# A change to a kernel

A Trainium2 kernel in raw Bass. Each change is traced through the code before it is run; then its result is given, and at the end why.

## The inputs

From the reference program:

~~~python
D_MODEL = 1024
BATCH = 1
SEQ = 1024
DEPTH = 2
N_MIX = 2
N_RWKV = (DEPTH + 1) // 2
N_ATTN = DEPTH // 2
N_VRES = max(N_RWKV - 1, 0)
RWKV_HEAD = 64
RWKV_HEADS = D_MODEL // RWKV_HEAD
DECAY_LORA = 64
ICLR_LORA = 64
VRES_LORA = 32
GATE_LORA = 128
GN_EPS = 64e-5
HEAD_DIM = 64
N_Q_HEADS = D_MODEL // HEAD_DIM
N_KV_HEADS = 4
GROUP = N_Q_HEADS // N_KV_HEADS
QKV_DIM = (N_Q_HEADS + 2 * N_KV_HEADS) * HEAD_DIM
WINDOW = 128
BLOCK = 128
ROPE_THETA = 500000.0
ROPE_DIM = HEAD_DIM // 4
D_FF = ((8 * D_MODEL // 3 + 255) // 256) * 256
RMS_EPS = 1e-6
kernel_name = "hybrid_rwkv7_swa_sink_swiglu_sandwich"
_drawn_inputs = setup_inputs
def setup_inputs(seed: int = 0) -> dict:
    key = jax.random.key(seed)
    ks = iter(jax.random.split(key, 40))
    D, H, N = D_MODEL, RWKV_HEADS, RWKV_HEAD
    nrm = lambda shape, scale: scale * jax.random.normal(next(ks), shape, jnp.float32)
    return {
        "x": nrm((BATCH, SEQ, D), 1.0),
        "norm_g": 1.0 + nrm((DEPTH, 4, D), 0.05),
        "rwkv_x_mix": jax.random.uniform(next(ks), (N_RWKV, 6, D), jnp.float32),
        "rwkv_w_rkv": nrm((N_RWKV, 3, D, D), D ** -0.5),
        "rwkv_w0": jax.random.uniform(next(ks), (N_RWKV, D), jnp.float32, -6.5, -1.5),
        "rwkv_w1": nrm((N_RWKV, D, DECAY_LORA), D ** -0.5),
        "rwkv_w2": nrm((N_RWKV, DECAY_LORA, D), 0.1 * DECAY_LORA ** -0.5),
        "rwkv_a0": nrm((N_RWKV, D), 0.1),
        "rwkv_a1": nrm((N_RWKV, D, ICLR_LORA), D ** -0.5),
        "rwkv_a2": nrm((N_RWKV, ICLR_LORA, D), 0.5 * ICLR_LORA ** -0.5),
        "rwkv_v0": 1.0 + nrm((N_VRES, D), 0.1),
        "rwkv_v1": nrm((N_VRES, D, VRES_LORA), D ** -0.5),
        "rwkv_v2": nrm((N_VRES, VRES_LORA, D), 0.5 * VRES_LORA ** -0.5),
        "rwkv_g1": nrm((N_RWKV, D, GATE_LORA), D ** -0.5),
        "rwkv_g2": nrm((N_RWKV, GATE_LORA, D), GATE_LORA ** -0.5),
        "rwkv_k_k": 0.85 + nrm((N_RWKV, D), 0.05),
        "rwkv_k_a": 1.0 + nrm((N_RWKV, D), 0.05),
        "rwkv_r_k": -0.04 + nrm((N_RWKV, H, N), 0.05),
        "rwkv_lnx_w": 1.0 + nrm((N_RWKV, D), 0.05),
        "rwkv_lnx_b": nrm((N_RWKV, D), 0.02),
        "rwkv_w_o": nrm((N_RWKV, D, D), D ** -0.5),
        "attn_w_qkv": nrm((N_ATTN, D, QKV_DIM), D ** -0.5),
        "attn_b_qkv": nrm((N_ATTN, QKV_DIM), 0.02),
        "attn_sinks": nrm((N_ATTN, N_Q_HEADS), 1.0),
        "attn_w_o": nrm((N_ATTN, N_Q_HEADS * HEAD_DIM, D), (N_Q_HEADS * HEAD_DIM) ** -0.5),
        "attn_b_o": nrm((N_ATTN, D), 0.02),
        "ffn_w_gate_up": nrm((DEPTH, D, 2 * D_FF), D ** -0.5),
        "ffn_w_down": nrm((DEPTH, D_FF, D), D_FF ** -0.5),
    }
def setup_inputs(seed=0):
    import zlib
    import numpy as np
    out = dict(_drawn_inputs(seed))
    spreads = {}
    factors = {'rwkv_w1': 8.0, 'rwkv_w2': 8.0, 'attn_sinks': 6.84}
    for name, (base, spread) in spreads.items():
        noise = np.random.default_rng([zlib.crc32(name.encode()), seed]).standard_normal(out[name].shape)
        drawn = base * np.exp(spread * noise) if base else spread * noise
        out[name] = __import__('jax').numpy.asarray(drawn.astype(out[name].dtype))
    for name, factor in factors.items():
        out[name] = (out[name] * factor).astype(out[name].dtype)
    return out
~~~

## The kernel

This version passes the check below. Parts that the changes do not touch are left out, as marked.

~~~python
from contextlib import ExitStack
import numpy as np
import concourse.bass as bass
from concourse import mybir
F32 = mybir.dt.float32
F32R = mybir.dt.float32r
ALU = mybir.AluOpType
ACT = mybir.ActivationFunctionType
AX_X = mybir.AxisListType.X
LN_EXP = "natural_log_exp_and_others"
P = 128
D = 1024
T = 1024
KT = D // P
HALF = 512
D_FF = 2816
FG = D_FF // (2 * P)
HD = 64
C = 64
NHP = D // P
# ... lines 21 to 26 left out
LN_SHIFT = 17
N_RKV, N_LORA, N_WO = 0, 24, 27
N_F0 = N_WO + 8
N_QKV = N_F0 + 6 * FG
# ... lines 31 to 36 stand in the diff
def shape_constants():
    i = np.arange(P)
    same = lambda n: (i[:, None] // n) == (i[None, :] // n)
    up = i[None, :] > i[:, None]
# ... lines 41 to 53 left out
    for h in (0, HD):
        for d in range(rope // 2):
            lo, hi = h + d, h + d + rope // 2
# ... lines 57 to 65 left out
    m0 = np.where(band & (kj >= P), 0, far).astype(np.float32)
    at = np.concatenate([cos, sin, perm, m0, m], 1).astype(np.float32)
    return base, rw, at
def build_program(nc, xT, wt, par, lora2, cbase, crw, cat, out):
    ctx = ExitStack()
    with ctx:
        def keep(stack, name, shape, dt=F32):
            return stack.enter_context(nc.sbuf_tensor(name, shape, dt))
        def sem(name):
            return ctx.enter_context(nc.semaphore(name))
        xh = keep(ctx, "xh", [P, KT, T], F32R)
        xl = keep(ctx, "xl", [P, KT, T], F32R)
# ... lines 78 to 80 left out
        sqb = keep(ctx, "sqb", [P, 2, T])
        tmp = keep(ctx, "tmp", [P, 2, T])
        cb = keep(ctx, "cb", [P, 3 * P])
        pr = keep(ctx, "pr", [P, NPAR])
        ident, ones, blk = (cb[:, i * P:(i + 1) * P] for i in range(3))
        rstd = keep(ctx, "rstd", [P, T])
        ps = ctx.enter_context(nc.psum_tensor("ps", [P, 4, T], F32))
# ... lines 88 to 94 left out
        lor = keep(s_ab, "lor", [P, 3, T])
        s_a = ExitStack()
        h = keep(s_a, "h", [P, KT, T + 1])
        xx = keep(s_a, "xx", [P, KT, T])
        ost = keep(s_a, "ost", [P, 2, T])
# ... lines 100 to 140 left out
        T0, T1, T2, T3 = (sqb[:, i // 2, (i % 2) * HALF:(i % 2) * HALF + HALF] for i in range(4))
        T4, T5, T6, T7 = (tmp[:, i // 2, (i % 2) * HALF:(i % 2) * HALF + HALF] for i in range(4))
        rkv_d = nc.dram_tensor("rkv_scratch", [3, NHP, P, T], F32).ap()
        x_d = nc.dram_tensor("x_scratch", [P, KT, T], F32).ap()
        c_in, a_in = sem("const_loaded"), sem("phase_const_loaded")
# ... lines 146 to 152 stand in the diff
        h_ready, xx_ready = sem("h_ready"), sem("shift_diff_ready")
        o_full, o_dma = [sem("spill0_full"), sem("spill1_full")], [sem("spill0_written"), sem("spill1_written")]
        lo_ready = sem("lora_ready")
        res_done = sem("residual_done")
        sg_ready, up_mul, hid_hi, hid_ready = (sem(n) for n in ("silu_ready", "hidden_ready", "hidden_hi_ready", "hidden_split"))
        dn_full, dn_evac, y_zero = sem("down_full"), sem("down_added"), sem("y_zeroed")
        st_full = [sem(f"st{i}_full") for i in range(14)]
        st_evac = [sem(f"st{i}_evac") for i in range(14)]
        dt_ready, x1_ready = sem("Dt_ready"), sem("X1_ready")
        e_ready = sem("E_ready")
        rhs_full, rhs_sbr, sa_full, sa_sbr, ds_full, s_ready = (sem(n) for n in (
            "rhs_full", "rhs_copied", "sa_full", "sa_copied", "chunk_done", "state_ready"))
        l_in, lg_in, r_in, k_in = sem("l2_loaded"), sem("l2g_loaded"), sem("r_loaded"), sem("k_loaded")
        v_in = [sem("v_loaded0"), sem("v_loaded1")]
        zw_f, za_f, mean_f, ss_f, var_f, g_f, bon_f = (sem(n + "_full") for n in ("zw", "za", "mean", "ss", "var", "g", "bonus"))
        zw_e, za_e, mean_e, ss_e, var_e, g_e, bon_e = (sem(n + "_read") for n in ("zw", "za", "mean", "ss", "var", "g", "bonus"))
        ksq_r, s_r, sm_r, P_r, ssm_r, rinv_r, prep_done, rk_r, sp_ready = (sem(n) for n in (
            "key_square", "decay_sum", "decay_sum_prev", "decays", "ss_clamped", "key_rnorm", "prep_done", "rk_ready", "state_decayed"))
        y_sb, yc_r, ysq_r, yrs_r, z_r, zhi_r, z_ready = (sem(n) for n in (
            "y_copied", "y_centred", "y_square", "y_rstd", "z_ready", "z_hi", "z_split"))
        pq_r = sem("post_params")
        y_tile, pp_r = sem("y_tile_done"), sem("prep_params")
        raw_r, rot_f, rot_r = sem("qkv_raw"), sem("rotated_full"), sem("rope_done")
        vtr_f, vtr_r, kd_r, pad_r = sem("v_transposed"), sem("v_tokens"), sem("keys_ready"), sem("kv_padded")
        s_f, sm_m, nm_r, p_r, p_n, pt_f, pt_r, o_f, o_r = (sem(n) for n in (
            "scores_full", "scores_masked", "max_ready", "probs_ready", "probs_normed",
            "pT_full", "pT_copied", "o_full", "o_hi"))
        oz_r, den_r = sem("o_split"), sem("denominators_ready")
        st_out = sem("out_written")
        class Own:
            def __init__(self, eng, s):
                self.eng, self.s, self.n, self.r = eng, s, 0, 0
            def link(self, ins):
                self.n += 1
                ins.then_inc(self.s, 1)
                self.eng.wait_ge(self.s, self.r + self.n)
        def bank(b):
            return ps[:, b // 2, (b % 2) * HALF:(b % 2) * HALF + HALF]
        def halves():
            return [(0, HALF), (HALF, T)]
        def inv_bank(s, g):
            return (2 * s + g) % 3
        def prior(s, g):
            e = 2 * s + g
            if e >= 3:
# ... lines 198 to 203 stand in the diff
        def _(sp):
            sp.dma_start(cb[:], cbase).then_inc(c_in, 16)
            sp.dma_start(pr[:], par).then_inc(c_in, 16)
            sp.dma_start(wst[:, 0, :], wt[0]).then_inc(w_dma[0], 16)
            sp.dma_start(wst[:, 1, :], wt[1]).then_inc(w_dma[1], 16)
            with sp.Fori(0, (N_ALL - 3) // 2) as i:
                for u in range(2):
                    sp.wait_ge(w_split, 2 * i + u + 1)
# ... lines 212 to 230 stand in the diff
            def load_piece(hp, pc, first):
                r = 2 * hp + pc
                if not first:
                    pool.wait_ge(prep_done, r)
# ... lines 235 to 243 left out
                pool.dma_start(rin[:], rkv_d[0, hp][:, cols]).then_inc(r_in, 16)
                pool.dma_start(kin[:], rkv_d[1, hp][:, cols]).then_inc(k_in, 16)
                pool.dma_start(vin[:, pc, :], rkv_d[2, hp][:, cols]).then_inc(v_in[pc], 16)
# ... lines 247 to 250 left out
            def merge_masks(k, a, nopr):
                for g in range(2):
# ... lines 253 to 255 left out
                    for lv in range(3):
                        ins = pool.tensor_tensor(Et[g][:, lv], Sm[a][g][:, :, 0, :],
# ... lines 258 to 273 left out
            with pool.Fori(1, NHP - 1) as hp:
                body(hp, False, False)
            body(NHP - 1, False, True)
            pool.wait_ge(z_ready, 16)
# ... lines 278 to 289 stand in the diff
            pool.memset(kd[:, :, 0:P], 0.0)
            pool.memset(vt[:, 0, :, :], 0.0).then_inc(pad_r, 1)
            for it in range(NB * NKV):
                pool.wait_ge(den_r, it + 1)
                for i in range(4):
                    p_i = sc[:, it % 3, i * 2 * P:(i + 1) * 2 * P]
                    ins = pool.tensor_scalar(p_i, p_i, st[:, it % 3, 5, i:i + 1], None, ALU.mult)
# ... lines 297 to 323 stand in the diff
                    for lo, hi in halves():
                        ins = pe.matmul(ps[:, 3, lo:hi], ones, sqb[:, kt % 2, lo:hi],
                                        start=(kt == 0), stop=(kt == KT - 1))
                    ins.then_inc(sq_used, 1)
            stats(0)
            def rkv(j, t, r):
# ... lines 330 to 336 stand in the diff
                with pe.Fori(0, 2) as i:
                    for t in range(4):
                        rkv(j, t, i)
# ... lines 340 to 346 stand in the diff
                b = bank(inv_bank(s, g))
                ps_, pg, back = prior(s, g)
                if not (back and nopr):
                    pe.wait_ge(st_evac[ps_], 2 * (k - back) + pg + 1)
                cols = slice(a * 256 + g * P, a * 256 + g * P + P)
                if s < 2:
                    hh = slice(HD * s, HD * s + HD)
                    for i, L in enumerate((Bt, Kt)):
# ... lines 355 to 453 left out
            def post(e, p, hp, pc, alone):
# ... lines 455 to 467 left out
                else:
# ... lines 469 to 472 left out
                    mm(bank(B_AUX1), l2g[:], lor[:, 2, cols], True).then_inc(g_f, 1)
# ... lines 474 to 510 left out
            pe.wait_ge(lo_ready, 3)
# ... lines 512 to 516 left out
            with pe.Fori(1, NHP - 1) as hp:
# ... lines 518 to 520 left out
                post(e, 15, NHP - 1, 1, 2)
            def project(n0, m0):
                for t in range(8):
# ... lines 524 to 537 stand in the diff
                                                start=(kt == 0 and j == 0), stop=(kt == KT - 1 and j == 2))
                    ins.then_inc(w_used, 1)
                def down(G, n, ws, cc, buf, gated):
                    pe.wait_ge(w_split, n + 1)
                    for m in range(4):
                        if cc == 0 and gated:
                            pe.wait_ge(sg_ready if m % 2 == 0 else up_mul, 2 * (G + 1) + m // 2 + 1)
                        else:
                            pe.wait_ge(dn_evac, 8 * G + 4 * cc + m - 3)
                        for kk in range(2):
                            pe.wait_ge(hid_ready, 2 * G + kk + 1)
# ... lines 549 to 553 left out
                        ins.then_inc(dn_full, 1)
                G = FG * L
                for t in range(4):
                    gate_up(n0 + t, (s0 + t) % 2, t)
                for t in range(4):
                    pe.wait_ge(sg_ready if t % 2 == 0 else up_mul, 2 * G + t // 2 + 1)
# ... lines 560 to 562 left out
                def group(g, n, buf):
                    for t in range(4):
                        pe.wait_ge(dn_evac, 8 * (g - 2) + 4 + t + 1)
                        gate_up(n + t, (s0 + t) % 2, t)
                    down(g - 1, n + 4, s0, 0, 1 - buf, True)
                    down(g - 1, n + 5, 1 - s0, 1, 1 - buf, True)
                with pe.Fori(0, (FG - 3) // 2) as i:
                    for v in range(2):
                        group(2 * i + G + 2 + v, 12 * i + n0 + 10 + 6 * v, v)
                group(G + FG - 1, n0 + 4 + 6 * (FG - 2), 0)
# ... lines 573 to 580 stand in the diff
                n = N_QKV + l
                dense(n, 0, l % 2, None, 7 * KT)
            def turn(l):
                sl = 2 + l % 2
                pe.wait_ge(mm_evac, 8 + l + 1)
# ... lines 586 to 639 left out
                if it >= 1:
                    values(it - 1)
                probs(it)
# ... lines 643 to 652 stand in the diff
            def w_round(n, r, after):
                act.wait_ge(w_dma[n % 2], 8 * r + 16 * (n // 2 + 1))
# ... lines 655 to 702 stand in the diff
                b = bank(inv_bank(s, g))
                act.wait_ge(st_full[s], 2 * k + g + 1)
                if s == 2:
                    if not (type(k) is int and k < 2):
# ... lines 707 to 716 left out
                act.activation(dst, b[:, 0:n], ACT.Copy).then_inc(st_evac[s], 1)
            def scan(f, hp, u, first):
# ... lines 719 to 723 left out
                if ph == 0:
                    act.wait_ge(rhs_full, n + 1)
                    act.activation(rhs_sb[tp, :], b[tp, 0:P], ACT.Copy).then_inc(rhs_sbr, 1)
                elif ph == 1:
# ... lines 728 to 730 left out
                    act.activation(SA[g][tp, :], b[tp, P:2 * P], ACT.Copy).then_inc(sa_sbr, 1)
            def prep(e, r, hp, pc):
                if e == 0:
# ... lines 734 to 739 left out
                    act.activation(T0, bank(B_AUX0), ACT.Sigmoid, bias=pcp[:, 0:1]).then_inc(zw_e, 1)
                    act.wait_ge(za_f, r + 1)
                    act.activation(T5, bank(B_AUX1), ACT.Sigmoid, bias=pcp[:, 1:2]).then_inc(za_e, 1)
                    act.preload_act_table_set(LN_EXP)
                    act.wait_ge(k_in, 16 * (r + 1))
                    act.activation(T6, kin[:], ACT.Square, scale=pcp[:, 2:3]).then_inc(ksq_r, 1)
# ... lines 746 to 751 left out
                else:
                    act.wait_ge(ss_e, r + 1)
                    own.link(act.activation(T6, T6, ACT.Ln, scale=float(2 ** LN_SHIFT)))
                    act.activation(T6, T6, ACT.Exp, scale=-0.5, bias=pr[:, KSH:KSH + 1]).then_inc(rinv_r, 1)
            def post(e, p, hp, pc):
                if e == 0:
                    act.wait_ge(y_tile, 4 * (p + 1))
                    act.activation(ysb[:], bank(B_Y), ACT.Copy).then_inc(y_sb, 1)
                elif e == 1:
                    act.wait_ge(yc_r, p + 1)
                    act.activation(psq, ysb[:], ACT.Square).then_inc(ysq_r, 1)
# ... lines 763 to 766 left out
                else:
                    act.wait_ge(z_r, p + 1)
                    act.activation(xh[:, hp, pc * HALF:(pc + 1) * HALF], zt, ACT.Copy).then_inc(zhi_r, 1)
# ... lines 770 to 802 left out
            n, per = own.n, 4
            with act.Fori(1, NHP - 1) as hp:
                own.r = per * hp - per
                body(hp, False, False)
            assert own.n == n + per
            own.n, own.r = n + per * (NHP - 2), 0
# ... lines 809 to 815 stand in the diff
                    if bias is None:
                        ins = act.activation(y[:, t, :], ps[:, t % 4, :], ACT.Copy)
# ... lines 818 to 828 stand in the diff
                def silu(g, i, count):
                    act.wait_ge(w_used, count)
                    if not (type(g) is int and g == 0):
                        act.wait_ge(up_mul, 2 * g + i - 1)
                    act.activation(sqb[:, i, :], ps[:, 2 * i, :], ACT.Silu).then_inc(sg_ready, 1)
                def hidden(g, i, buf):
                    act.wait_ge(up_mul, 2 * g + i + 1)
                    act.activation(hidh[:, buf, i, :], tmp[:, i, :], ACT.Copy).then_inc(hid_hi, 1)
                G = FG * L
# ... lines 838 to 845 left out
                def group(g, n, r, u, prev, buf):
# ... lines 847 to 855 left out
                    w_round(n + 6, r, (dn_full, 8 * (g - 1) + 4))
                group(G + 1, n0 + 4, 0, used + 4, (w_used, used + 4), 1)
                with act.Fori(0, (FG - 3) // 2) as i:
                    for v in range(2):
                        g = 2 * i + G + 2 + v
                        group(g, n0 + 10 + 6 * v, 12 * i, 8 * i + used + 8 + 4 * v, (dn_full, 8 * (g - 2) + 8), v)
# ... lines 862 to 875 stand in the diff
                act.wait_ge(w_used, U0 + l + 1)
                if l >= 2:
                    act.wait_ge(rot_r, l - 1)
                act.activation(tmp[:, l % 2, :], ps[:, l % 2, :], ACT.Identity,
                               bias=pr[:, BQKV + l:BQKV + l + 1]).then_inc(mm_evac, 1)
            def v_out(l):
                act.wait_ge(rot_f, l + 1)
                kv = 2 * (l - 10)
                act.activation(vt[:, 1:NB + 1, kv:kv + 2, :].rearrange("p n a b -> p n (a b)"),
                               ps[:, 2 + l % 2, :].rearrange("p (n c) -> p n c", c=P), ACT.Copy).then_inc(rot_r, 1)
# ... lines 886 to 895 left out
            def soft(it):
# ... lines 897 to 899 left out
                for i in range(4):
                    ins = act.activation(sc[:, b, i * 2 * P:(i + 1) * 2 * P], sc[:, b, i * 2 * P:(i + 1) * 2 * P], ACT.Exp,
                                         bias=st[:, b, 1, i:i + 1], accum_out=st[:, b, 2, i:i + 1])
                ins.then_inc(p_r, 1)
            def turned(it):
# ... lines 905 to 907 left out
                act.activation(pT[:].rearrange("p a b -> p (a b)"), ps[:, 2, :], ACT.Copy).then_inc(pt_r, 1)
            def o_hi(it):
                n, kv = it // NKV, it % NKV
                act.wait_ge(o_f, it + 1)
                act.activation(xh[:, 2 * kv:2 * kv + 2, n * P:(n + 1) * P],
                               bank(6 + it % 2)[:, 0:2 * P].rearrange("p (a b) -> p a b", b=P), ACT.Copy).then_inc(o_r, 1)
# ... lines 914 to 917 left out
            for it in range(IT):
                if it >= 1:
                    o_hi(it - 1)
                turned(it)
                if it + 2 < IT:
# ... lines 923 to 937 stand in the diff
            stt = dve.scalar_tensor_tensor
# ... lines 939 to 993 stand in the diff
                if s < 2:
                    dve.wait_ge(st_full[s], 2 * k + g + 1)
                    if s == 0 and not (type(k) is int and k < 2):
                        dve.wait_ge(y_tile, 2 * k - 3 + g)
                    dve.tensor_tensor(Sm[a][g][:, s].rearrange("p (i j) c -> p i (j c)", i=2),
                                      b.rearrange("p (i c) -> p i c", i=2),
                                      m_si.unsqueeze(1).to_broadcast([P, 2, 2 * P]), ALU.mult).then_inc(st_evac[s], 1)
                    if s == 1:
                        dve.wait_ge(st_evac[0], 2 * k + g + 1)
                        dve.wait_ge(st_evac[1], 2 * k + g + 1)
                        dve.tensor_tensor(Dt[g][:], Sm[a][g][:, :, 0, :], mu8.unsqueeze(1).to_broadcast([P, 2, P]),
                                          ALU.mult).then_inc(dt_ready, 1)
                        dve.wait_ge(dt_ready, 2 * k + g + 1)
                        dve.tensor_tensor(TT[a][g][:, 0], Dt[g][:], ident.unsqueeze(1).to_broadcast([P, 2, P]),
                                          ALU.add).then_inc(x1_ready, 1)
# ... lines 1009 to 1012 left out
                elif s in (6, 13):
                    dve.wait_ge(st_full[s], 2 * k + g + 1)
                    dve.tensor_tensor(tt0, tt0, b[:, 0:2 * P], ALU.add).then_inc(st_evac[s], 1)
                elif s in (9, 11):
                    dve.wait_ge(st_full[s], 2 * k + g + 1)
                    tt = TT[a][g][:].rearrange("p a b c -> p (a b c)")
                    dve.tensor_tensor(tt, tt, b, ALU.add).then_inc(st_evac[s], 1)
            def scan(f, hp, u, first):
# ... lines 1021 to 1024 left out
                if ph == 0:
# ... lines 1026 to 1033 left out
                    dve.tensor_scalar(SP[:], S[:], pe_col, None, ALU.mult).then_inc(sp_ready, 1)
# ... lines 1035 to 1043 left out
            def prep(e, r, hp, pc, after):
                if e == 0:
                    if pc == 0:
                        src = pr[:, W0:W0 + 40].rearrange("p (v h) -> p v h", h=NHP)[:, :, hp:hp + 1] if type(hp) is int else \
                            pr[:, W0:W0 + 40].rearrange("p (v h) -> p v h", h=NHP)[:, :, bass.ds(hp, 1)]
                        own.link(dve.tensor_copy(pcp[:, 0:5].unsqueeze(2), src))
                        dve.tensor_scalar(pcp[:, 5:6], pcp[:, 3:4], -1.0, 1.0, ALU.mult, ALU.add).then_inc(pp_r, 1)
# ... lines 1051 to 1079 left out
            def post(e, p, hp, pc):
                if e == 0:
                    if pc == 0:
                        src = pr[:, LNW:LNW + 16].rearrange("p (v h) -> p v h", h=NHP)
                        src = src[:, :, hp:hp + 1] if type(hp) is int else src[:, :, bass.ds(hp, 1)]
# ... lines 1085 to 1087 left out
                elif e == 1:
# ... lines 1089 to 1093 left out
                    dve.tensor_tensor(zt, zt, bank(B_AUX1), ALU.mult).then_inc(z_r, 1)
                else:
                    dve.wait_ge(zhi_r, p + 1)
                    cols = slice(pc * HALF, pc * HALF + HALF)
                    dve.tensor_tensor(xl[:, hp, cols], zt, xh[:, hp, cols].bitcast(F32), ALU.subtract).then_inc(z_ready, 1)
# ... lines 1099 to 1125 left out
            dve.wait_ge(lo_ready, 3)
# ... lines 1127 to 1139 left out
            with dve.Fori(1, NHP - 1) as hp:
                own.r = per * hp - per
                body(hp, False, False)
            assert own.n == n + per, own.n - n
            own.n, own.r = n + per * (NHP - 2), 0
            body(NHP - 1, False, True)
            for e in range(3):
# ... lines 1147 to 1155 stand in the diff
                def hidden(g, i):
                    dve.wait_ge(sg_ready, 2 * g + i + 1)
                    dve.wait_ge(w_used, used(g, i))
                    dve.tensor_tensor(tmp[:, i, :], sqb[:, i, :], ps[:, 2 * i + 1, :], ALU.mult).then_inc(up_mul, 1)
                def hidden_lo(g, i, buf):
                    dve.wait_ge(hid_hi, 2 * g + i + 1)
                    dve.tensor_tensor(hidl[:, buf, i, :], tmp[:, i, :], hidh[:, buf, i, :].bitcast(F32),
                                      ALU.subtract).then_inc(hid_ready, 1)
                def used(g, i):
                    return (N_F0 if L == 0 else N_F0 + 4 * FG + 20) + 4 * (g - G) + 2 * i + 2
                def add(g, m):
                    dve.wait_ge(dn_full, 8 * g + m + 1)
                    dve.tensor_tensor(y[:, m, :], y[:, m, :], ps[:, m % 4, :], ALU.add).then_inc(dn_evac, 1)
# ... lines 1169 to 1175 left out
                dve.wait_ge(y_zero, L + 1)
                def group(g, n, buf):
# ... lines 1178 to 1185 left out
                    for m in range(4):
                        add(g - 1, m)
                    w_lo(n + 6, s0)
                    for m in range(4, 8):
                        add(g - 1, m)
                group(G + 1, n0 + 4, 1)
                with dve.Fori(0, (FG - 3) // 2) as i:
                    for v in range(2):
# ... lines 1194 to 1209 stand in the diff
                dve.wait_ge(rot_f, l + 1)
                own.link(dve.tensor_tensor(b, rot, sinT, ALU.mult))
                own.link(dve.tensor_tensor(raw, raw, cosT, ALU.mult))
                if l < 8:
                    own.link(dve.tensor_tensor(raw, raw, b, ALU.add))
                    dve.tensor_scalar(q[:, l, :], raw, SCALE, None, ALU.mult).then_inc(rot_r, 1)
                else:
                    kv = 2 * (l - 8)
                    dve.tensor_tensor(kd[0:HD, kv, P:], raw[0:HD, :], b[0:HD, :], ALU.add).then_inc(kd_r, 1)
                    dve.tensor_tensor(kd[HD:P, kv + 1, P:], raw[HD:P, :], b[HD:P, :], ALU.add).then_inc(rot_r, 1)
# ... lines 1220 to 1225 left out
            def masked(it):
# ... lines 1227 to 1232 left out
                dve.tensor_tensor(s3, ps[:, it % 2, :].rearrange("p (i c) -> p i c", c=2 * P),
                                  msk[min(n, 1)].unsqueeze(1).to_broadcast([P, 4, 2 * P]), ALU.add).then_inc(sm_m, 1)
# ... lines 1235 to 1239 left out
                dve.tensor_tensor(st[:, b, 3, :], st[:, b, 1, :], sk, ALU.add).then_inc(nm_r, 1)
# ... lines 1241 to 1245 left out
            def o_lo(it):
# ... lines 1247 to 1249 left out
                dve.tensor_tensor(xl[:, 2 * kv:2 * kv + 2, dst], bank(6 + it % 2)[:, 0:2 * P].rearrange("p (a b) -> p a b", b=P),
                                  xh[:, 2 * kv:2 * kv + 2, dst].bitcast(F32), ALU.subtract).then_inc(oz_r, 1)
# ... lines 1252 to 1258 left out
                if it + 2 < IT:
                    masked(it + 2)
                if it >= 1:
                    o_lo(it - 1)
# ... lines 1263 to 1273 stand in the diff
        k, n = w.shape
        return w.reshape(k // P, P, n // P, P).transpose(2, 1, 0, 3).reshape(n // P, P, -1)
    def wide(w):
        return np.concatenate([w, np.zeros((w.shape[0], P - w.shape[1]), w.dtype)], 1)
    def ffn(L):
        gu, dn = tiles(f["ffn_w_gate_up"][L]), f["ffn_w_down"][L]
        dn = dn.reshape(FG, 2, P, 2, HALF).transpose(0, 3, 2, 1, 4).reshape(FG, 2, P, T)
# ... lines 1281 to 1306 left out
    xT = f["x"][0].T.reshape(KT, P, T).transpose(1, 0, 2)
# ... lines 1308 to 1321 left out
~~~

## The check

Each version is built for the chip and then run in the instruction-level simulator with its race detector on. The run must end, and the outputs must be finite and agree with the reference within bounds. A version can fail by a data race, a semaphore race, a deadlock, NaN or inf, wrong values, a read of memory that it has not written, or a refusal by the build. The simulator fills memory that was never written with NaN and refuses most reads of bytes that still belong to an earlier tile.

## Change 1, to the kernel above

~~~diff
--- before.py
+++ after.py
@@ -31,6 +31,7 @@
 N_AO = N_QKV + 12
 N_F1 = N_AO + 8
 N_ALL = N_F1 + 6 * FG
+MIX_LAST = (7, 15, 23, 24, 25)
 G0, MIX, W0, A0, KK, KA, RK, LNW, LNB = 0, 64, 112, 120, 128, 136, 144, 152, 160
 BQKV, BO, SINK, EPS_RMS, EPS_GN, KSH = 168, 180, 188, 204, 205, 206
 NPAR = 207
@@ -146,7 +147,11 @@
         w_dma = [sem("w_loaded0"), sem("w_loaded1")]
         w_hi, w_split, w_used = sem("w_hi_ready"), sem("w_split_ready"), sem("w_tile_used")
         mm_evac = sem("tile_evacuated")
+        x_first = [sem(f"x_part{i}_loaded") for i in range(4)]
         x_in, x_out = sem("x_loaded"), sem("x_saved")
+        x_odd, x_used, xx_odd = sem("x_odd_split_ready"), sem("x_tile_used"), sem("shift_diff_odd_ready")
+        acc_sq, acc_done, sum_full = sem("y_square_ready"), sem("y_squares_added"), sem("y_sum_full")
+        scaled, res_odd = sem("y_scaled"), sem("residual_odd_done")
         sq_ready, sq_used, rs_ready = sem("square_ready"), sem("square_used"), sem("rstd_ready")
         xn_ready, xhi_ready, x_ready = sem("normed_ready"), sem("x_hi_ready"), sem("x_split_ready")
         act_own, dve_own, pool_own = sem("scalar_step"), sem("vector_step"), sem("pool_step")
@@ -198,6 +203,10 @@
                 return (e - 3) // 2, (e - 3) % 2, 0
             e = {0: 27, 1: 25, 2: 26}[e]
             return e // 2, e % 2, 1
+        def xs(kt):
+            return (tmp if kt % 4 < 2 else sqb)[:, kt % 2, :]
+        def wait_x(eng, n):
+            eng.wait_ge(x_odd if n % 2 else x_ready, n // 2 + 1)
         B_SC, B_Y, B_AUX0, B_AUX1 = 3, 4, 5, 6
         block = ctx.enter_context(nc.Block())
         @block.sync
@@ -212,19 +221,42 @@
                     sp.dma_start(wst[:, u, :], wt[2 * i + 2 + u]).then_inc(w_dma[u], 16)
             sp.wait_ge(w_split, N_ALL - 2)
             sp.dma_start(wst[:, 0, :], wt[N_ALL - 1]).then_inc(w_dma[0], 16)
+            for kt in range(KT):
+                sp.wait_ge(res_odd if kt % 2 else res_done, KT // 2 * 3 + kt // 2 + 1)
+                sp.dma_start(out[:, kt, :], x[:, kt, :]).then_inc(st_out, 16)
+            sp.wait_ge(st_out, 16 * KT)
         @block.gpsimd
         def _(pool):
             own = Own(pool, pool_own)
-            pool.dma_start(h[:, :, 1:T + 1], xT).then_inc(x_in, 16)
+            for i in range(4):
+                pool.dma_start(h[:, 2 * i:2 * i + 2, 1:T + 1], xT[:, 2 * i:2 * i + 2, :]).then_inc(x_first[i], 16)
             own.link(pool.memset(h[:, :, 0:1], 0.0))
-            for kt in range(KT):
+            def lo_part(b, kt):
+                pool.wait_ge(xhi_ready, b + kt + 1)
+                pool.tensor_tensor(xl[:, kt, :], xs(kt), xh[:, kt, :].bitcast(F32), ALU.subtract).then_inc(x_odd, 1)
+            def lo_odd(b):
+                for kt in range(1, KT, 2):
+                    lo_part(b, kt)
+            for kt in range(1, KT, 2):
                 pool.wait_ge(h_ready, kt + 1)
-                pool.tensor_tensor(xx[:, kt, :], h[:, kt, 0:T], h[:, kt, 1:T + 1], ALU.subtract).then_inc(xx_ready, 1)
-            with pool.Fori(0, 12) as i:
-                for u in range(2):
-                    pool.wait_ge(o_full[u], i + 1)
-                    pool.dma_start(rkv_d.rearrange("a b p t -> (a b) p t")[2 * i + u], ost[:, u, :]).then_inc(o_dma[u], 16)
-            pool.wait_ge(x_ready, 6 * KT)
+                pool.tensor_tensor(xx[:, kt, :], h[:, kt, 0:T], h[:, kt, 1:T + 1], ALU.subtract).then_inc(xx_odd, 1)
+                if kt >= 3:
+                    lo_part(0, kt - 2)
+            lo_part(0, KT - 1)
+            for j in range(3):
+                def spill(i, u):
+                    pool.wait_ge(o_full[u], i + 4 * j + 1)
+                    pool.dma_start(rkv_d[j][2 * i + u], ost[:, u, :]).then_inc(o_dma[u], 16)
+                with pool.Fori(0, 3) as i:
+                    for u in range(2):
+                        spill(i, u)
+                spill(3, 0)
+                lo_odd(KT * (j + 1))
+                spill(3, 1)
+            for j in (4, 5):
+                lo_odd(KT * j)
+            wait_x(pool, 6 * KT - 2)
+            wait_x(pool, 6 * KT - 1)
             pool.wait_ge(o_dma[0], 16 * 12)
             pool.wait_ge(o_dma[1], 16 * 12)
             pool.dma_start(cr[:], crw).then_inc(a_in, 16)
@@ -278,12 +310,23 @@
             pool.wait_ge(ds_full, 16 * NHP)
             pool.wait_ge(e_ready, 2 * 32)
             pool.dma_start(x[:], xT).then_inc(x_in, 16)
-            def ffn_zero(L):
-                pool.wait_ge(res_done, KT * (2 * L + 1))
+            def residual_odd(i):
+                for kt in range(1, KT, 2):
+                    pool.wait_ge(scaled, KT * i + kt)
+                    pool.tensor_tensor(x[:, kt, :], x[:, kt, :], y[:, kt, :], ALU.add).then_inc(res_odd, 1)
+            def ffn_zero(i):
+                pool.wait_ge(res_done, KT // 2 * (i + 1))
+                pool.wait_ge(res_odd, KT // 2 * (i + 1))
                 pool.memset(y[:], 0.0).then_inc(y_zero, 1)
+            pool.wait_ge(x_in, 16)
+            residual_odd(0)
+            lo_odd(6 * KT)
             ffn_zero(0)
-            pool.wait_ge(res_done, KT * 2)
+            residual_odd(1)
+            pool.wait_ge(res_done, KT // 2 * 2)
+            pool.wait_ge(res_odd, KT // 2 * 2)
             pool.dma_start(x_d, x[:]).then_inc(x_out, 16)
+            lo_odd(7 * KT)
             pool.wait_ge(x_out, 16)
             pool.wait_ge(xn_ready, KT * 2)
             pool.dma_start(ca[:], cat).then_inc(a_in, 16)
@@ -297,27 +340,34 @@
                 ins.then_inc(p_n, 1)
             pool.wait_ge(oz_r, NB * NKV)
             pool.dma_start(x[:], x_d).then_inc(x_in, 16)
-            ffn_zero(1)
-            for kt in range(KT):
-                pool.wait_ge(res_done, KT * 3 + kt + 1)
-                pool.dma_start(out[:, kt, :], x[:, kt, :]).then_inc(st_out, 16)
-            pool.wait_ge(st_out, 16 * KT)
+            pool.wait_ge(x_in, 32)
+            residual_odd(2)
+            lo_odd(8 * KT)
+            ffn_zero(2)
+            residual_odd(3)
         @block.tensor
         def _(pe):
             pe.wait_ge(c_in, 32)
-            def dense(n, r, slot, free, xb):
+            def dense(n, r, slot, free, xb, count_x=False):
                 pe.wait_ge(w_split, n + r + 1)
                 if free is not None:
                     pe.wait_ge(mm_evac, free + r)
                 for kt in range(KT):
                     if xb is not None:
-                        pe.wait_ge(x_ready, xb + kt + 1)
+                        wait_x(pe, xb + kt)
                     for j, (a, b) in enumerate(((wh, xh), (wh, xl), (wl, xh))):
                         for lo, hi in halves():
                             ins = pe.matmul(ps[:, slot, lo:hi], a[:, n % 2, kt * P:(kt + 1) * P],
                                             b[:, kt, lo:hi], start=(kt == 0 and j == 0),
                                             stop=(kt == KT - 1 and j == 2))
+                    if count_x and kt < KT - 1:
+                        ins.then_inc(x_used, 1)
                 ins.then_inc(w_used, 1)
+            def stats_y(i):
+                pe.wait_ge(acc_done, (KT - 1) * (i + 1))
+                for lo, hi in halves():
+                    ins = pe.matmul(ps[:, 3, lo:hi], ones, rstd[:, lo:hi], start=True, stop=True)
+                ins.then_inc(sum_full, 1)
             def stats(nn):
                 for kt in range(KT):
                     pe.wait_ge(sq_ready, KT * nn + kt + 1)
@@ -330,7 +380,7 @@
                 n = 8 * j + t
                 if n >= 4:
                     pe.wait_ge(o_full[t % 2], (n - 4) // 2 + 1 + 2 * r)
-                dense(n, 4 * r, t % 4, None, KT * j)
+                dense(n, 4 * r, t % 4, None, KT * j, True)
             for t in range(8):
                 rkv(0, t, 0)
             for j in (1, 2):
@@ -340,7 +390,7 @@
             for j in range(3):
                 n = N_LORA + j
                 pe.wait_ge(o_full[n % 2], (n - 4) // 2 + 1)
-                dense(n, 0, n % 4, None, KT * (3 + j))
+                dense(n, 0, n % 4, None, KT * (3 + j), True)
             def mm(o, a, b, start, stop=True):
                 return pe.matmul(o, a, b, start=start, stop=stop, skip_group_check=True)
             def stage(s, g, k, a, nopr):
@@ -524,14 +574,14 @@
                     dense(n0 + t, 0, t % 4, m0 + t - 3 if t >= 4 else None, None)
             pe.wait_ge(z_ready, 16)
             project(N_WO, 0)
+            stats_y(0)
             stats(1)
-            stats(2)
             def ffn(L, n0, xb):
                 s0 = n0 % 2
                 def gate_up(n, ws, t):
                     pe.wait_ge(w_split, n + 1)
                     for kt in range(KT):
-                        pe.wait_ge(x_ready, xb + kt + 1)
+                        wait_x(pe, xb + kt)
                         for j, (a, b) in enumerate(((wh, xh), (wh, xl), (wl, xh))):
                             for lo, hi in halves():
                                 ins = pe.matmul(ps[:, t, lo:hi], a[:, ws, kt * P:(kt + 1) * P], b[:, kt, lo:hi],
@@ -573,8 +623,8 @@
                 down(G + FG - 1, n0 + 6 * FG - 2, s0, 0, 0, False)
                 down(G + FG - 1, n0 + 6 * FG - 1, 1 - s0, 1, 0, False)
             ffn(0, N_F0, 6 * KT)
-            stats(3)
-            stats(4)
+            stats_y(1)
+            stats(2)
             def qkv(l):
                 if l >= 2:
                     pe.wait_ge(mm_evac, 8 + l - 1)
@@ -643,10 +693,10 @@
             values(IT - 1)
             pe.wait_ge(oz_r, IT)
             project(N_AO, 20)
-            stats(5)
-            stats(6)
+            stats_y(2)
+            stats(3)
             ffn(1, N_F1, 8 * KT)
-            stats(7)
+            stats_y(3)
         @block.scalar
         def _(act):
             own = Own(act, act_own)
@@ -655,48 +705,50 @@
                 if after:
                     act.wait_ge(*after)
                 act.activation(wh[:, n % 2, :], wst[:, n % 2, :], ACT.Copy).then_inc(w_hi, 1)
-            def squares(nn, src, ready):
+            def squares(nn, src):
                 for kt in range(KT):
-                    if ready:
-                        act.wait_ge(ready[0], ready[1] + (kt + 1 if ready[2] else 0))
+                    if nn == 0:
+                        act.wait_ge(x_first[kt // 2], 16)
+                    else:
+                        act.wait_ge(res_odd if kt % 2 else res_done, KT // 2 * (nn - 1) + kt // 2 + 1)
                     if KT * nn + kt >= 2:
                         act.wait_ge(sq_used, KT * nn + kt - 1)
                     act.activation(sqb[:, kt % 2, :], src(kt), ACT.Square).then_inc(sq_ready, 1)
-            def root(nn, after):
+            def square_y(i, t, ready):
+                act.wait_ge(*ready)
+                if t >= 3:
+                    act.wait_ge(acc_done, (KT - 1) * i + t - 2)
+                act.activation(sqb[:, t % 2, :] if t else rstd[:], y[:, t, :], ACT.Square).then_inc(acc_sq, 1)
+            def root(summed, after):
                 act.preload_act_table_set(LN_EXP)
-                act.wait_ge(sq_used, KT * nn + KT)
+                act.wait_ge(*summed)
                 if after:
                     act.wait_ge(*after)
                 own.link(act.activation(rstd[:], ps[:, 3, :], ACT.Ln, bias=pr[:, EPS_RMS:EPS_RMS + 1], scale=1.0 / D))
                 act.activation(rstd[:], rstd[:], ACT.Exp, scale=-0.5).then_inc(rs_ready, 1)
-            def x_round(b):
+            def x_round(b, used=None):
                 for kt in range(KT):
                     act.wait_ge(xn_ready, b + kt + 1)
-                    act.activation(xh[:, kt, :], tmp[:, kt % 2, :], ACT.Copy).then_inc(xhi_ready, 1)
+                    if used is not None:
+                        act.wait_ge(*((x_used, (KT - 1) * (used - 1) + kt + 1) if kt < KT - 1 else (w_used, used)))
+                    act.activation(xh[:, kt, :], xs(kt), ACT.Copy).then_inc(xhi_ready, 1)
             act.wait_ge(c_in, 32)
             w_round(0, 0, None)
-            squares(0, lambda kt: h[:, kt, 1:T + 1], (x_in, 16, False))
-            root(0, None)
-            def spill(n, r):
-                w_round(n + 1, 4 * r, (w_used, n + 4 * r) if n >= 1 else None)
-                act.wait_ge(w_used, n + 4 * r + 1)
-                if n >= 2:
-                    act.wait_ge(o_dma[n % 2], 32 * r + 16 * (n // 2))
-                act.activation(ost[:, n % 2, :], ps[:, n % 4, :], ACT.Copy).then_inc(o_full[n % 2], 1)
+            squares(0, lambda kt: h[:, kt, 1:T + 1])
+            root((sq_used, KT), None)
             x_round(0)
-            for t in range(8):
-                spill(t, 0)
-            for j in (1, 2):
-                x_round(KT * j)
-                with act.Fori(0, 2) as i:
-                    for t in range(4):
-                        spill(8 * j + t, i)
-            for j, f in enumerate((ACT.Tanh, ACT.Copy, ACT.Sigmoid)):
-                n = N_LORA + j
-                x_round(KT * (3 + j))
-                w_round(n + 1, 0, (w_used, n))
+            for n in range(N_LORA + 3):
+                w_round(n + 1, 0, (w_used, n) if n >= 1 else None)
+                if n in MIX_LAST:
+                    x_round(KT * (MIX_LAST.index(n) + 1), n + 1)
                 act.wait_ge(w_used, n + 1)
-                act.activation(lor[:, j, :], ps[:, n % 4, :], f).then_inc(lo_ready, 1)
+                if n < N_LORA:
+                    if n >= 2:
+                        act.wait_ge(o_dma[n % 2], 16 * (n // 2))
+                    act.activation(ost[:, n % 2, :], ps[:, n % 4, :], ACT.Copy).then_inc(o_full[n % 2], 1)
+                else:
+                    f = (ACT.Tanh, ACT.Copy, ACT.Sigmoid)[n - N_LORA]
+                    act.activation(lor[:, n - N_LORA, :], ps[:, n % 4, :], f).then_inc(lo_ready, 1)
             def evac(s, g, k, a):
                 if s not in (2, 3, 4, 7, 8, 10, 12):
                     return
@@ -809,7 +861,7 @@
             body(NHP - 1, False, True)
             for e in range(4):
                 post(e, 15, NHP - 1, 1)
-            def project(n0, m0, used, bias):
+            def project(i, n0, m0, used, bias):
                 for t in range(8):
                     w_round(n0 + t + 1, 0, (w_used, used + t))
                     act.wait_ge(w_used, used + t + 1)
@@ -818,11 +870,11 @@
                     else:
                         ins = act.activation(y[:, t, :], ps[:, t % 4, :], ACT.Identity, bias=pr[:, bias + t:bias + t + 1])
                     ins.then_inc(mm_evac, 1)
-            project(N_WO, 0, N_WO, None)
-            squares(1, lambda kt: y[:, kt, :], (mm_evac, 0, True))
-            root(1, None)
-            squares(2, lambda kt: x[:, kt, :], (res_done, 0, True))
-            root(2, (res_done, KT))
+                    square_y(i, t, (mm_evac, m0 + t + 1))
+            project(0, N_WO, 0, N_WO, None)
+            root((sum_full, 1), None)
+            squares(1, lambda kt: x[:, kt, :])
+            root((sq_used, 2 * KT), (scaled, KT))
             x_round(6 * KT)
             def ffn(L, n0, used):
                 s0 = n0 % 2
@@ -862,14 +914,15 @@
                 g = G + FG - 1
                 group(g, n0 + 4 + 6 * (FG - 2), 0, used + 4 * (FG - 1), (dn_full, 8 * (g - 2) + 8), 0)
                 w_round(n0 + 6 * FG - 1, 0, (dn_full, 8 * (g - 1) + 8))
-                if L == 0:
-                    w_round(n0 + 6 * FG, 0, (dn_full, 8 * g + 4))
+                for m in range(8):
+                    if m == 4 and L == 0:
+                        w_round(n0 + 6 * FG, 0, (dn_full, 8 * g + 4))
+                    square_y(2 * L + 1, m, (dn_evac, 8 * g + m + 1))
             U0 = N_F0 + 4 * FG
             ffn(0, N_F0, N_F0)
-            squares(3, lambda kt: y[:, kt, :], (dn_evac, 8 * FG, False))
-            root(3, (xn_ready, 7 * KT))
-            squares(4, lambda kt: x[:, kt, :], (res_done, KT, True))
-            root(4, (res_done, 2 * KT))
+            root((sum_full, 2), None)
+            squares(2, lambda kt: x[:, kt, :])
+            root((sq_used, 3 * KT), (scaled, 2 * KT))
             x_round(7 * KT)
             def heads_in(l):
                 w_round(N_QKV + l + 1, 0, (w_used, U0 + l) if l >= 1 else (dn_full, 8 * FG))
@@ -923,15 +976,13 @@
                     soft(it + 2)
             o_hi(IT - 1)
             act.wait_ge(oz_r, IT)
-            project(N_AO, 20, U0 + 12, BO)
-            squares(5, lambda kt: y[:, kt, :], (mm_evac, 20, True))
-            root(5, None)
-            squares(6, lambda kt: x[:, kt, :], (res_done, 2 * KT, True))
-            root(6, (res_done, 3 * KT))
+            project(2, N_AO, 20, U0 + 12, BO)
+            root((sum_full, 3), None)
+            squares(3, lambda kt: x[:, kt, :])
+            root((sq_used, 4 * KT), (scaled, 3 * KT))
             x_round(8 * KT)
             ffn(1, N_F1, U0 + 20)
-            squares(7, lambda kt: y[:, kt, :], (dn_evac, 16 * FG, False))
-            root(7, (xn_ready, 9 * KT))
+            root((sum_full, 4), None)
         @block.vector
         def _(dve):
             own = Own(dve, dve_own)
@@ -939,55 +990,64 @@
             def w_lo(n, ws):
                 dve.wait_ge(w_hi, n + 1)
                 dve.tensor_tensor(wl[:, ws, :], wst[:, ws, :], wh[:, ws, :].bitcast(F32), ALU.subtract).then_inc(w_split, 1)
-            def x_split(b, make, used):
+            def x_split(b, make):
                 def lo(kt):
                     dve.wait_ge(xhi_ready, b + kt + 1)
-                    dve.tensor_tensor(xl[:, kt, :], tmp[:, kt % 2, :], xh[:, kt, :].bitcast(F32), ALU.subtract).then_inc(x_ready, 1)
-                if used:
-                    dve.wait_ge(*used)
+                    dve.tensor_tensor(xl[:, kt, :], xs(kt), xh[:, kt, :].bitcast(F32), ALU.subtract).then_inc(x_ready, 1)
                 for kt in range(KT):
-                    if b + kt >= 2:
-                        dve.wait_ge(x_ready, b + kt - 1)
+                    if b + kt >= 4:
+                        wait_x(dve, b + kt - 4)
                     make(kt).then_inc(xn_ready, 1)
-                    if kt >= 1:
-                        lo(kt - 1)
-                lo(KT - 1)
+                    if kt >= 2 and kt % 2 == 0:
+                        lo(kt - 2)
+                lo(KT - 2)
             def g_col(c, kt):
                 return pr[:, c + kt:c + kt + 1]
             def normed(gc):
                 def make(kt):
-                    return stt(out=tmp[:, kt % 2, :], in0=x[:, kt, :], scalar=g_col(gc, kt), in1=rstd[:], op0=ALU.mult, op1=ALU.mult)
+                    return stt(out=xs(kt), in0=x[:, kt, :], scalar=g_col(gc, kt), in1=rstd[:], op0=ALU.mult, op1=ALU.mult)
                 return make
-            def residual(i, gc, nn, ready):
-                dve.wait_ge(rs_ready, nn + 1)
+            def add_square(i, t):
+                dve.wait_ge(acc_sq, KT * i + t + 1)
+                if t > 1:
+                    dve.wait_ge(acc_done, (KT - 1) * i + t - 1)
+                dve.tensor_tensor(rstd[:], rstd[:], sqb[:, t % 2, :], ALU.add).then_inc(acc_done, 1)
+            def residual(i, gc, ready):
+                dve.wait_ge(rs_ready, 2 * i + 2)
                 if ready:
                     dve.wait_ge(*ready)
-                for kt in range(KT):
-                    own.link(stt(out=y[:, kt, :], in0=y[:, kt, :], scalar=g_col(gc, kt), in1=rstd[:], op0=ALU.mult, op1=ALU.mult))
-                    dve.tensor_tensor(x[:, kt, :], x[:, kt, :], y[:, kt, :], ALU.add).then_inc(res_done, 1)
+                for j in range(KT // 2):
+                    for kt in (2 * j + 1, 2 * j):
+                        stt(out=y[:, kt, :], in0=y[:, kt, :], scalar=g_col(gc, kt), in1=rstd[:], op0=ALU.mult, op1=ALU.mult).then_inc(scaled, 1)
+                    dve.wait_ge(scaled, KT * i + 2 * j + 2)
+                    dve.tensor_tensor(x[:, 2 * j, :], x[:, 2 * j, :], y[:, 2 * j, :], ALU.add).then_inc(res_done, 1)
             w_lo(0, 0)
             dve.wait_ge(rs_ready, 1)
             dve.wait_ge(pool_own, 1)
-            for kt in range(KT):
+            def first_norm(kt):
                 stt(out=h[:, kt, 1:T + 1], in0=h[:, kt, 1:T + 1], scalar=g_col(G0, kt), in1=rstd[:],
                     op0=ALU.mult, op1=ALU.mult).then_inc(h_ready, 1)
+                if kt % 2 == 0:
+                    dve.wait_ge(h_ready, kt + 1)
+                    dve.tensor_tensor(xx[:, kt, :], h[:, kt, 0:T], h[:, kt, 1:T + 1], ALU.subtract).then_inc(xx_ready, 1)
             def mixed(j):
                 def make(kt):
-                    dve.wait_ge(xx_ready, kt + 1)
-                    return stt(out=tmp[:, kt % 2, :], in0=xx[:, kt, :], scalar=g_col(MIX + KT * j, kt), in1=h[:, kt, 1:T + 1],
+                    if j == 0 and kt + 2 < KT:
+                        first_norm(kt + 2)
+                    if j == 0:
+                        dve.wait_ge(xx_odd if kt % 2 else xx_ready, kt // 2 + 1)
+                        dve.wait_ge(h_ready, kt + 1)
+                    return stt(out=xs(kt), in0=xx[:, kt, :], scalar=g_col(MIX + KT * j, kt), in1=h[:, kt, 1:T + 1],
                                op0=ALU.mult, op1=ALU.add)
                 return make
-            x_split(0, mixed(0), None)
-            for t in range(8):
-                w_lo(t + 1, (t + 1) % 2)
-            for j in (1, 2):
-                x_split(KT * j, mixed(j), (w_used, 8 * j))
-                with dve.Fori(0, 2) as i:
-                    for t in range(4):
-                        w_lo(4 * i + 8 * j + t + 1, (t + 1) % 2)
-            for j in range(3):
-                x_split(KT * (3 + j), mixed(3 + j), (w_used, N_LORA + j))
-                w_lo(N_LORA + j + 1, (N_LORA + j + 1) % 2)
+            first_norm(0)
+            first_norm(1)
+            x_split(0, mixed(0))
+            for n in range(N_LORA + 3):
+                w_lo(n + 1, (n + 1) % 2)
+                if n in MIX_LAST:
+                    j = MIX_LAST.index(n) + 1
+                    x_split(KT * j, mixed(j))
             def evac(s, g, k, a):
                 b = bank(inv_bank(s, g))
                 tt0 = TT[a][g][:, 0].rearrange("p a b -> p (a b)")
@@ -1147,9 +1207,11 @@
                 post(e, 15, NHP - 1, 1)
             for t in range(8):
                 w_lo(N_WO + t + 1, (N_WO + t + 1) % 2)
-            residual(0, G0 + KT, 1, (x_in, 32))
+                if t >= 1:
+                    add_square(0, t)
+            residual(0, G0 + KT, (x_in, 16))
             dve.wait_ge(rs_ready, 3)
-            x_split(6 * KT, normed(G0 + 2 * KT), None)
+            x_split(6 * KT, normed(G0 + 2 * KT))
             def ffn(L, n0):
                 s0 = n0 % 2
                 G = FG * L
@@ -1194,16 +1256,17 @@
                         group(2 * i + G + 2 + v, 12 * i + n0 + 10 + 6 * v, v)
                 group(G + FG - 1, n0 + 4 + 6 * (FG - 2), 0)
                 w_lo(n0 + 6 * FG - 1, 1 - s0)
-                for m in range(4):
+                for m in range(8):
+                    if m == 4 and L == 0:
+                        w_lo(n0 + 6 * FG, s0)
                     add(G + FG - 1, m)
-                if L == 0:
-                    w_lo(n0 + 6 * FG, s0)
-                for m in range(4, 8):
-                    add(G + FG - 1, m)
+                    if m >= 2:
+                        add_square(2 * L + 1, m - 1)
+                add_square(2 * L + 1, 7)
             ffn(0, N_F0)
-            residual(1, G0 + 3 * KT, 3, None)
+            residual(1, G0 + 3 * KT, None)
             dve.wait_ge(rs_ready, 5)
-            x_split(7 * KT, normed(G0 + 4 * KT), None)
+            x_split(7 * KT, normed(G0 + 4 * KT))
             def rotate(l):
                 raw, rot, b = tmp[:, l % 2, :], ps[:, 2 + l % 2, :], sqb[:, l % 2, :]
                 dve.wait_ge(mm_evac, 8 + l + 1)
@@ -1263,11 +1326,13 @@
             o_lo(IT - 1)
             for t in range(8):
                 w_lo(N_AO + t + 1, (N_AO + t + 1) % 2)
-            residual(2, G0 + 5 * KT, 5, (x_in, 48))
+                if t >= 1:
+                    add_square(2, t)
+            residual(2, G0 + 5 * KT, (x_in, 32))
             dve.wait_ge(rs_ready, 7)
-            x_split(8 * KT, normed(G0 + 6 * KT), None)
+            x_split(8 * KT, normed(G0 + 6 * KT))
             ffn(1, N_F1)
-            residual(3, G0 + 7 * KT, 7, None)
+            residual(3, G0 + 7 * KT, None)
 def lay_out(i):
     f = {k: np.asarray(v) for k, v in i.items()}
     def tiles(w):
~~~

### Trace

1. Hunks in order.
- Constants: MIX_LAST = (7, 15, 23, 24, 25).
- Semaphores: x_first[0..3], x_odd, x_used, xx_odd, acc_sq, acc_done, sum_full, scaled, res_odd. That is 12 new ones and no new buffer.
- Helpers: `xs(kt)` gives four slots (tmp 0/1, sqb 0/1). `wait_x` picks x_odd or x_ready by parity.
- Sync takes over the output DMAs.
- Pool: split input load, odd `xx`, odd `xl`, unrolled spills, odd residual adds, `ffn_zero(0)` and `(2)`.
- PE: `count_x`, `stats_y` on ps[:,3], fewer `stats`.
- Act: `square_y` into rstd/sqb, new `root` waits, unrolled loop over 27 tiles.
- DVE: `first_norm`, halved `x_split`, `add_square`, reordered `residual`.

2. Semaphore space. The printed declarations come to about 130 before the change and about 142 after, below the 256 that the Trainium skill gives per core. No SBUF is added.

3. Input load. Four DMAs each have their own semaphore. Act waits `x_first[kt // 2], 16` before squaring h[kt]. DVE waits rs_ready 1, which follows all eight squares, and `pool_own, 1` covers column 0. x_in loses its first user, so x reaches 16 and later 32. `residual(0, ..., (x_in, 16))`, `(x_in, 32)` and both pool waits agree with that.

4. First mix. DVE runs first_norm(0) and (1); make(0) then runs first_norm(2), and so on up to first_norm(7) inside make(5). Could pool and DVE block each other? Pool kt=1 waits h_ready 2. At kt=3 it waits 4 (make(1)) and then runs lo_part(0,1). make(5) waits x_odd 1, which needs only xx[3] and xhi_ready 2. Pool kt=5 waits h_ready 6 (make(3)), then lo_part 3. make(7) waits x_odd 2 and xx_odd 4; the latter needs h_ready 8, issued in make(5). No cycle forms.

5. Slot reuse in xs. make(kt) overwrites the slot of kt-4 after `wait_x(dve, b + kt - 4)`. That lo itself waited xhi_ready, so act's read of the slot is over too. For b=0, kt=2,3, the sqb slots were last read by the PE statistics, and rs_ready 1 follows sq_used 8. lo(0), lo(2), lo(4) are issued at kt=2, 4, 6 and lo(6) last, so make(4) and make(6) wait on work already queued.

6. xh/xl overwrite while dense still reads. In dense n, x_used after kt is 7n+kt+1. Act waits `(KT - 1) * (used - 1) + kt + 1` with used = n+1, which is the same number; kt=7 uses w_used n+1. For n=7, kt=0 this is 50: seven tiles give 49, plus one. The Trainium skill says matmuls complete in program order, so the increment on the last of the three products covers the xl reads. Both lo writers wait xhi_ready, which follows act's wait. MIX_LAST matches the last tiles 7, 15, 23 of r, k, v and LoRA tiles 24, 25.

7. Deadlock around the boundaries. At n=7 act does w_round(8), then x_round(8), then evacuates tile 7. Pool runs three loop trips (tiles 0-5), `spill(3, 0)` (tile 6, evacuated earlier), then lo_odd(8), and only afterwards `spill(3, 1)` for tile 7. Dense 7 needs o_full[1] ≥ 2 (tile 3), already done. The j=1 and j=2 boundaries repeat this with tiles 14/15 and 22/23. lo_odd(32) and lo_odd(40) follow the spill of tile 23, which act evacuated before n=24. Act's evacuation of n=8 waits o_dma[0] ≥ 64, exactly tiles 0, 2, 4, 6. Pool's wait `i + 4 * j + 1` equals n//2+1.

8. Freeing h/xx/ost. Pool waits wait_x(46) and wait_x(47), i.e. x_ready 24 and x_odd 24; six rounds of four give these. x_odd 24 needs xn_ready 48, the last make. Both o_dma waits remain.

9. square_y and add_square. Act writes rstd at t=0 and sqb[t%2] afterwards; from t=3 it waits acc_done 7i+t-2, the add of t-2. `add_square` waits acc_sq 8i+t+1 and its own preceding add. Are earlier readers of rstd finished? For i=1 act has been through x_round(6*KT), hence all xn_ready, the readers of rstd. That replaces the removed `(xn_ready, 7 * KT)`. The i=3 case has x_round(8*KT) likewise. sqb after silu: act's `hidden` waits up_mul, and `square_y` also waits dn_evac of the last group.

10. Tail of ffn(0), interleaved. DVE: add 0, 1, 2, square-add 1, add 3, square-add 2, w_lo, add 4, and so on. Its w_lo needs act's w_round at m=4, which sits after square_y(3), needing dn_evac 8g+4 and acc_done 7i+1. Both precede. square_y(4) needs acc_done 7i+2, done at m=3. In the projections, add_square(t) needs PE tile t, whose w_split came from w_lo at t-1. Both orders move.

11. stats_y on banks 6 and 7. PE waits acc_done 7(i+1). The seventh add needs square_y(7), which waits the evacuation or add of slot 3, so no engine still reads ps[:,3]. The `stats` that follows waits sq_ready, issued by act after root's Ln read that slot. Each half starts and stops alone, so no group is shared.

12. root. The y form waits sum_full, so PE and DVE have finished with rstd before Ln overwrites it. The x form waits `(scaled, KT * ...)`, all eight reads of rstd by the residual. rs_ready runs 1..8: residuals at 2, 4, 6, 8 and norms at 1, 3, 5, 7, as coded. sq counts run 8, 16, 24, 32.

13. residual. DVE scales y in the order 1, 0, 3, 2, 5, 4, 7, 6. Pool waits scaled 8i+kt: 1 gives y1, 3 gives y3, 7 gives y7. The even add waits 8i+2j+2. res_done and res_odd gain four per residual; squares(nn) waits 4(nn-1)+kt//2+1, ffn_zero waits 4 and 12, the save waits 8 and 8, and the output 12+kt//2+1. All agree.

14. Pool's late reads of tmp/sqb. silu, hidden and heads_in write those slots only after a w_used from a PE tile whose eight wait_x cover both parities. For the loads of ca and the kd memset, `pool.wait_ge(xn_ready, KT * 2)` holds trivially. However, lo_odd(7*KT) now stands before it and waits xhi_ready 64, so all normed reads of x are past. Where ca and kd lie is left out.

15. Operands on pool. `tensor_tensor` on SBUF operands only, fp32 inputs, an F32R output in xl. The Trainium skill forbids GpSimd PSUM, and xs, xh, x, y are SBUF. It does not say whether GpSimd may write float32r, so this is residual risk.

16. Weighing: no count or order failed. The riskiest new access is pool's odd `xl` write beside PE's streaming reads, closed by `pool.wait_ge(xhi_ready, b + kt + 1)` behind act's x_used wait. The forecast is a pass, with remaining doubt about the left-out lines and the float32r output.

Verdict before the run: it passes the check (chance of passing: 85 in 100).

### Result

The version passed the check.

## Why change 1 passed

A near version deadlocked:

~~~text
DeadlockException: Deadlock detected!
simulate(): machine quiescent with 52 timeline(s) still parked — deadlock:
  core 0 I-10619: parked on SemWait { wait: SyncWait { sync_type: semaphore, id: 125, ant_name: Some("normed_ready"), wait_mode: sem_ge_imm, wait_value: Some(14), wait_reg: None }, receive_overhead_ns: 4 }
  core 0 I-1262: parked on SemWait { wait: SyncWait { sync_type: semaphore, id: 114, ant_name: Some("x_odd_split_ready"), wait_mode: sem_ge_imm, wait_value: Some(5), wait_reg: None }, receive_overhead_ns: 29 }
~~~

From that version to this one:

~~~diff
--- before.py
+++ after.py
@@ -245,9 +245,13 @@
             lo_part(0, KT - 1)
             for j in range(3):
-                with pool.Fori(0, 4) as i:
+                def spill(i, u):
+                    pool.wait_ge(o_full[u], i + 4 * j + 1)
+                    pool.dma_start(rkv_d[j][2 * i + u], ost[:, u, :]).then_inc(o_dma[u], 16)
+                with pool.Fori(0, 3) as i:
                     for u in range(2):
-                        pool.wait_ge(o_full[u], i + 4 * j + 1)
-                        pool.dma_start(rkv_d[j][2 * i + u], ost[:, u, :]).then_inc(o_dma[u], 16)
+                        spill(i, u)
+                spill(3, 0)
                 lo_odd(KT * (j + 1))
+                spill(3, 1)
             for j in (4, 5):
                 lo_odd(KT * j)
~~~

The place most likely to break is the first mix boundary. At n = 7 Act runs `x_round(8)` before copying tile 7 out and raising `o_full[1]` to 4. DVE's make for `b + kt` = 13 first calls `wait_x(dve, 9)`, which is x_odd ≥ 5. Pool supplies that fifth increment in `lo_part(8, 1)`.

In the near version all four trips of `pool.Fori(0, 4)` stood before `lo_odd(KT * (j + 1))`. The last spill waits `o_full[1]` ≥ 4, so Pool never reached the odd parts. The message fits. Normed_ready 14 is Act's `act.wait_ge(xn_ready, b + kt + 1)` at b = 8, kt = 5. X_odd_split_ready 5 is likely PE's `wait_x` at piece 9, though the DVE wait above asks for the same value. Pool's wait is not named in the printed lines, but it closes the cycle: Act waits for DVE, DVE for Pool, Pool for Act.

The passing version leaves tile 7 to `spill(3, 1)` after `lo_odd(KT * (j + 1))`. The earlier `spill(3, 0)` needs only tile 6, which Act copied out before the round. The same order serves tiles 15 and 23.

The rule comes from code and message: a queue held at a wait reaches nothing behind it. No chip run was made.

The trace in hindsight. The forecast was right. Step 7 decided it: it placed `lo_odd(8)` before the spill of tile 7, with Act evacuating that tile only after `x_round(8)`, which is the order the near version lacked. It did not spell out the cycle that the other order makes.



Step 16 named Pool's `xl` write as the riskiest access; the near run points at the boundary of step 7 instead. The pass settles, for the build and simulator only, step 15's doubt about a Pool write to float32r and the left-out placement of `ca` and `kd` in step 14. Step 8 did not print which later buffers reuse h, xx and ost, and relied on the waits alone.

To carry over. When part of a pipeline stage moves to a queue that also drains outputs, check at each round boundary that every drain wait ahead of the new work can be met before the producer of that drain itself needs the new work.
